# A change to a kernel

A Trainium2 kernel in raw Bass. Each change is traced through the code before it is run; then its result is given, and at the end why.

## The inputs

From the reference program:

~~~python
D_MODEL = 1024
BATCH = 1
SEQ = 1024
DEPTH = 1
MEM_LEN = 256
C_CONV = D_MODEL
CONV_WIDTH = 31
SB_HEADS = 16
SB_HEAD_DIM = D_MODEL // SB_HEADS
D_ATT = SB_HEADS * SB_HEAD_DIM
N_BRANCHES = 2
D_IN = 2 * C_CONV + 3 * D_ATT + N_BRANCHES * D_MODEL
Q_BLOCK = 128
XA_HEADS = 4
XA_HEAD_DIM = D_MODEL // XA_HEADS
PEER_HEADS = 8
PEER_KEYS = 128
PEER_EXPERTS = PEER_KEYS * PEER_KEYS
PEER_QDIM = 256
PEER_HALF = PEER_QDIM // 2
PEER_TOPK = 16
TOK_BLOCK = 128
EPS = 1e-6
kernel_name = "hybrid_conv_stickbreak_peer_block"
_drawn_inputs = setup_inputs
def setup_inputs(seed: int = 0) -> dict:
    key = jax.random.key(seed)
    ks = jax.random.split(key, 26)
    def nrm(k, shape, scale):
        return jax.random.normal(k, shape, jnp.float32) * scale
    def gain(k, shape):
        return 1.0 + 0.01 * jax.random.normal(k, shape, jnp.float32)
    L = DEPTH
    return {
        "x": nrm(ks[0], (BATCH, SEQ, D_MODEL), 1.0),
        "mem": nrm(ks[1], (BATCH, MEM_LEN, D_MODEL), 1.0),
        "norm_mix_g": gain(ks[2], (L, D_MODEL)),
        "w_in": nrm(ks[3], (L, D_MODEL, D_IN), D_MODEL ** -0.5),
        "b_gate": nrm(ks[4], (L, N_BRANCHES * D_MODEL), 0.1),
        "conv_dw_w": nrm(ks[5], (L, CONV_WIDTH, C_CONV), CONV_WIDTH ** -0.5),
        "conv_dw_b": nrm(ks[6], (L, C_CONV), 0.02),
        "conv_ln_g": gain(ks[7], (L, C_CONV)),
        "conv_ln_b": nrm(ks[8], (L, C_CONV), 0.02),
        "w_conv_out": nrm(ks[9], (L, C_CONV, D_MODEL), C_CONV ** -0.5),
        "w_attn_out": nrm(ks[10], (L, D_ATT, D_MODEL), D_ATT ** -0.5),
        "w_out": nrm(ks[11], (L, D_MODEL, D_MODEL), D_MODEL ** -0.5),
        "norm_xattn_g": gain(ks[12], (L, D_MODEL)),
        "norm_mem_g": gain(ks[13], (L, D_MODEL)),
        "w_xq": nrm(ks[14], (L, D_MODEL, D_MODEL), D_MODEL ** -0.5),
        "w_xkv": nrm(ks[15], (L, D_MODEL, 2 * D_MODEL), D_MODEL ** -0.5),
        "w_xo": nrm(ks[16], (L, D_MODEL, D_MODEL), D_MODEL ** -0.5),
        "norm_ffn_g": gain(ks[17], (L, D_MODEL)),
        "w_peer_q": nrm(ks[18], (L, D_MODEL, PEER_HEADS * PEER_QDIM), D_MODEL ** -0.5),
        "peer_sub_keys": nrm(ks[19], (L, 2, PEER_KEYS, PEER_HALF), PEER_HALF ** -0.5),
        "peer_u": nrm(ks[20], (L, PEER_EXPERTS, D_MODEL), D_MODEL ** -0.5),
        "peer_v": nrm(ks[21], (L, PEER_EXPERTS, D_MODEL), PEER_HEADS ** -0.5),
        "norm_final_g": gain(ks[22], (D_MODEL,)),
    }
def setup_inputs(seed=0):
    import zlib
    import numpy as np
    out = dict(_drawn_inputs(seed))
    spreads = {}
    factors = {'norm_mix_g': 4.025,
     'conv_ln_g': 5.307,
     'conv_ln_b': 3.843,
     'norm_xattn_g': 8.0,
     'norm_mem_g': 8.0,
     'norm_ffn_g': 26.352,
     'norm_final_g': 31.792}
    for name, (base, spread) in spreads.items():
        noise = np.random.default_rng([zlib.crc32(name.encode()), seed]).standard_normal(out[name].shape)
        drawn = base * np.exp(spread * noise) if base else spread * noise
        out[name] = __import__('jax').numpy.asarray(drawn.astype(out[name].dtype))
    for name, factor in factors.items():
        out[name] = (out[name] * factor).astype(out[name].dtype)
    return out
~~~

## The kernel

This version passes the check below. Parts that the changes do not touch are left out, as marked.

~~~python
from contextlib import ExitStack
import numpy as np
import concourse.bass as bass
from concourse import mybir
P = 128
D = 1024
T = 1024
M = 256
NC = D // P
NT = T // P
H = 512
TAPS = 31
PAD = TAPS - 1
PAIRS_PER_HEAD = 6
QUERY_AT = 3
TAIL_PAIRS = 5
# ... lines 17 to 19 left out
PH = 8
# ... lines 21 to 24 left out
GATE_SCALE = 32768.0
GT = 3
HALF = (384, 256)
TD = sum(HALF)
DENSE = (slice(0, HALF[0]), slice(HALF[0], TD))
ND = NT - GT
# ... lines 31 to 33 left out
SLOTS = 8
# ... lines 35 to 53 left out
    def sem(self, name, start=0):
        self.sems.append(self.nc.alloc_semaphore(name=f"{self.tag}_{name}"))
        if start:
            self.nc.gpsimd.sem_inc(self.sems[-1], start)
        return self.sems[-1]
# ... lines 59 to 82 left out
        nc.scalar.activation(self.rstd, self.rstd, ACT.Exp, scale=-0.5).then_inc(self.rooted, 1)
# ... lines 84 to 113 left out
def three_pass(nc, out, terms, first=True, last=True):
# ... lines 115 to 122 left out
        self.raw, self.hi, self.lo = buffers
        self.loaded = [m.sem(f"w_loaded{s}", start=16 * loads) for s in range(2)]
        self.hi_made, self.lo_made = m.sem("whi_made", start=ready), m.sem("wlo_made", start=ready)
# ... lines 126 to 128 left out
    def load(self, sync, stream, n, slot, first=False):
# ... lines 130 to 142 left out
def mixer_phase(nc, carry, front, wide, weights, y_total, gates, xT, gain, wstream, w_next, conv_w, y_out, attn_out, gate_out, gate_consts):
    with Phase(nc, "mix") as m:
# ... lines 145 to 292 left out
            def body(j, par, jj, more):
                nj, npar, njj = following(j, par, jj)
                for c in range(2, more):
                    n, _, slot = chunk(nj, npar, njj, c)
                    w.load(sync, wstream, n, slot)
                if not more:
                    next_stage()
                sync.wait_ge(conv_step, TAPS * j + TAPS)
                sync.dma_start(y_out[:, ds(j, 1), :], ybuf[:, par:par + 1, :]).then_inc(y_stored[par], 16)
                if not more:
                    sync.wait_ge(logit_stored[0], 33)
                    for s in range(2):
                        sync.dma_start(gates.gate[:, s], gate_out[:, 0, s]).then_inc(gates_loaded, 16)
                    for dst, src in zip((gates.gb, gates.lng, gates.lnb), gate_consts):
                        sync.dma_start(dst[:], src).then_inc(gates_loaded, 16)
                    sync.wait_ge(next_low, 2)
                    sync.dma_start(w.raw[:, 1], w_next[3]).then_inc(next_loaded[3], 16)
                if more:
                    store_logits(nj)
                if more:
                    sync.wait_ge(o_copied, 4 * j + 4 + 1)
                    sync.dma_start(attn_out[:, ds(j, 1), :], oT[:, par:par + 1, :]).then_inc(o_stored[par], 16)
# ... lines 315 to 322 left out
        def _(pool):
# ... lines 324 to 342 left out
            def body(j, par, jj, more):
                for i in range(NCELL):
                    if masked[i]:
                        for s in range(2):
                            mask(s, sp_raw, sp, sp_done, j, i)
                    low_part(pool, nc.gpsimd, j, 0, i)
                    for g in ends[i - 1] if i else ():
                        c, h = GROUPS[g]
                        if c != "turn" and h == 1 and c + 2 < more:
                            n, _, slot = chunk(*following(j, par, jj), c + 2)
                            w.split_low(pool, n, slot)
                    if masked[i]:
                        for s in range(2):
                            mask(s, wt_raw, wt, wt_done, j, i)
                    if not more and i in NEXT_AT:
                        n = NEXT_AT.index(i)
                        pool.wait_ge(next_high, n + 1)
                        nc.gpsimd.tensor_tensor(w.lo[:, n], w.raw[:, n], w.hi[:, n].bitcast(F32), ALU.subtract).then_inc(next_low, 1)
            pairs(pool, body)
        @block.scalar
        def _(act):
# ... lines 364 to 418 left out
            def body(j, par, jj, more):
                for i in range(NCELL):
                    a, n = col0[i], NCELL * j + i
                    for s in range(2):
                        act.wait_ge(sp_done[s], n + 1)
                        act.wait_ge(sp_used[s], n + 1)
                        nc.scalar.activation(sp_hi[:, s, a:H], sp[:, s, a:H], ACT.Copy).then_inc(sp_hi_made[s], 1)
                    if more and i:
                        for g in ends[i - 1]:
                            evict(*following(j, par, jj), g, more)
                    if not more and i in ATTN_HIGH_AT:
                        k = ATTN_HIGH_AT[i]
                        act.wait_ge(a_loaded[k % 2], 16 * (k // 2 + 1))
                        nc.scalar.activation(ahi[:, k], part[:, k % 2], ACT.Copy).then_inc(ahi_made, 1)
                    if not more and i in NEXT_AT:
                        slot = NEXT_AT.index(i)
                        act.wait_ge(next_loaded[slot], 16)
                        nc.scalar.activation(w.hi[:, slot], w.raw[:, slot], ACT.Copy).then_inc(next_high, 1)
                    if not more and i and closes[i - 1]:
                        outputs(j, par, jj, cells[i - 1][0], NCELL * j + i, more)
                    if more or i < NCELL - 1:
                        log_part(n + 1, col0[(i + 1) % NCELL])
                    for s in range(2):
                        act.wait_ge(lw_done[s], n + 1 + 1)
                        act.wait_ge(pv_done[s], n + 1)
                        ins = nc.scalar.activation(wt[:, s, a:H], lw[:, s, a:H], ACT.Exp)
                        ins.then_inc(wt_raw[s] if masked[i] else wt_done[s], 1)
                    if more and i and closes[i - 1]:
                        outputs(j, par, jj, cells[i - 1][0], NCELL * j + i, more)
                outputs(j, par, jj, 1, NCELL * j + NCELL, more)
# ... lines 449 to 463 left out
        def _(dve):
# ... lines 465 to 488 left out
            def qk_low(j, par, g):
# ... lines 490 to 492 left out
                high, low = ((q_hi, q_lo), (k_hi, k_lo))[c - 2]
# ... lines 494 to 536 left out
            def body(j, par, jj, more):
# ... lines 538 to 578 left out
        def _(pe):
            pe.wait_ge(const_made, 6)
            squares.sum(nc, pe, ones)
            def first_chunks():
# ... lines 583 to 586 left out
                for k in range(NC + 2):
                    for n, kk in ((0, k), (1, k - 2)):
# ... lines 589 to 591 left out
                        for h in range(2):
                            hs = slice(h * H, h * H + H)
                            mm = three_pass(nc, (gemm, zps)[n][:, h], [(w.hi[:, n, kk], w.lo[:, n, kk], hhi[:, kk, hs], hlo[:, kk, hs])],
                                            first=(kk == 0), last=(kk == NC - 1))
                            if kk == NC - 1:
                                mm.then_inc(group_done, 1)
            def project(j, par, jj, u):
# ... lines 599 to 610 left out
                n, _, slot = chunk(j, par, jj, c)
# ... lines 612 to 614 left out
                for k in range(k0, k0 + NC // 2):
                    mm = three_pass(nc, gemm[:, h], [(w.hi[:, slot, k], w.lo[:, slot, k], hhi[:, k, hs], hlo[:, k, hs])],
                                    first=(k == 0), last=(k == NC - 1))
# ... lines 618 to 660 left out
            def begin(n, k):
# ... lines 662 to 666 left out
                for h in range(2):
                    hs = slice(h * H, h * H + H)
                    three_pass(nc, carry[:, 2 * n + h], [(w.hi[:, n, k], w.lo[:, n, k], ahi[:, k, hs], alo[:, k, hs])],
                               first=(k == 0), last=False)
# ... lines 671 to 676 left out
            def body(j, par, jj, more):
                for i in range(NCELL):
                    for s in range(2):
                        if i < NCELL - 1:
                            z_cell(j, par, s, i + 1)
                        elif more:
                            z_cell(j + 1, 1 - par, s, 0)
                    for s in range(2):
                        add_own(j, s, i)
                    if more:
                        for u in halves(2 * i):
                            project(*following(j, par, jj), u)
                    if not more and i in BEGIN_AT:
                        begin(0, BEGIN_AT[i])
                    if not more and i == NCELL - 1:
                        begin(1, 0)
                    for s in range(2):
                        add_rest(j, s, i)
                    if more:
                        for u in halves(2 * i + 1):
                            project(*following(j, par, jj), u)
                    for s in range(2):
                        weigh(j, par, s, i, more)
                if not more:
                    for k in range(1, NC - 1):
                        begin(1, k)
# ... lines 703 to 713 left out
        self.hi, self.lo = [m.at(f"mem_{part}", [P, NC, M], F32R, at + 8192 * i) for i, part in enumerate(("hi", "lo"))]
# ... lines 715 to 718 left out
def merge_phase(nc, carry, front, wide, weights, y_total, gates, memory, xT, y_in, gate_in, wstream, half_out, x_out,
                memT, mem_gain, x_gain, w_next):
    with Phase(nc, "merge") as m:
# ... lines 722 to 750 left out
        product = m.sem("product")
# ... lines 752 to 769 left out
        def _(sync):
# ... lines 771 to 819 left out
        def _(pool):
            nc.gpsimd.memset(ones[:], 1.0).then_inc(ones_made, 1)
            pairs(pool, lambda n, i, s: w.split_low(pool, n, s), 1, NC + 1)
            def next_split_low(i):
                raw, high, low = next_w[i]
# ... lines 825 to 834 left out
        def _(pe):
            def chunk(n, s, xhi, xlo, made=None, between=None, k0=0):
                w.ready(pe, n)
                for h in range(2):
                    pe.wait_ge(bank_read, n * 2 + (h + 1))
                    hs = slice(h * H, h * H + H)
                    for k in range(k0, NC):
                        if made and h == 0:
                            pe.wait_ge(made, k + 1)
                        mm = three_pass(nc, banks[:, 2 * s + h], [(w.hi[:, s, k], w.lo[:, s, k], xhi[:, k, hs], xlo[:, k, hs])],
                                        first=(k == 0), last=(k == NC - 1))
# ... lines 846 to 876 left out
        def _(act):
# ... lines 878 to 915 left out
            def next_split_high(i):
                raw, high, _ = next_w[i]
# ... lines 918 to 945 left out
        def _(dve):
# ... lines 947 to 975 left out
            def scale(k0, k1):
# ... lines 977 to 979 left out
            def low(k0, k1):
                for k in range(k0, k1):
                    dve.wait_ge(zhi_made, k + 1)
                    nc.vector.tensor_tensor(zlo[:, k], xy[:, k], zhi[:, k].bitcast(F32), ALU.subtract).then_inc(zlo_made, 1)
# ... lines 984 to 1039 left out
def cross_attention_phase(nc, carry, front, wide, weights, memory, pairs, x_in, wstream, x_out, pairs_in, keysT, ffn_gain):
    with Phase(nc, "xattn") as m:
        HC = NC // XH
        MT = M // P
        S = NT // 2
        STEPS = XH * S
# ... lines 1046 to 1053 left out
        SLOTS = [(w.raw[:, 0], w.hi[:, 0], w.lo[:, 0], w.loaded[0]), (w.raw[:, 1], w.hi[:, 1], w.lo[:, 1], w.loaded[1]),
# ... lines 1055 to 1070 left out
        turned = m.ps("turned", [P, 2, MT, 2 * P])
# ... lines 1072 to 1092 left out
        def keys_high(act, n):
            raw, high, _, loaded = SLOTS[slot_of(n)]
            act.wait_ge(loaded, n // 3 * 16 + 16)
            nc.scalar.activation(high[:], raw[:], ACT.Copy).then_inc(w.hi_made, 1)
        def keys_low(eng, of, n):
            raw, high, low, _ = SLOTS[slot_of(n)]
# ... lines 1099 to 1101 left out
        def _(sync):
            sync.dma_start(x_in[:, NC - 1], xq[:, NC - 1]).then_inc(last_stored, 16)
            for n in range(4, KV + 2):
                raw, _, _, loaded = SLOTS[slot_of(n)]
# ... lines 1106 to 1127 left out
        def _(pool):
# ... lines 1129 to 1147 left out
        def _(pe):
# ... lines 1149 to 1159 left out
            for n in range(KV):
                w.ready(pe, n)
                pe.wait_ge(bank_read, n + 1)
                _, high, low, _ = SLOTS[slot_of(n)]
                for k in range(NC):
                    mm = three_pass(nc, gemm[:, n % 2, 0:M], [(high[:, k], low[:, k], mhi[:, k], mlo[:, k])],
                                    first=(k == 0), last=(k == NC - 1))
# ... lines 1167 to 1170 left out
            def project(n, slot, made=None):
                w.ready(pe, n)
                for h in range(2):
                    pe.wait_ge(bank_read, n * 2 + (h + 1 - KV))
                    hs = slice(h * H, h * H + H)
                    for k in range(NC):
                        if made and h == 0:
                            pe.wait_ge(made[0], made[1](k))
                        mm = three_pass(nc, gemm[:, h], [(w.hi[:, slot, k], w.lo[:, slot, k], hhi[:, k, hs], hlo[:, k, hs])],
                                        first=(k == 0), last=(k == NC - 1))
# ... lines 1181 to 1188 left out
            def turn(u):
# ... lines 1190 to 1230 left out
        def _(act):
# ... lines 1232 to 1234 left out
            def values(k):
                act.wait_ge(v_turned, k + 1)
                nc.scalar.activation(v[:, :, k * P:k * P + P], turned[:, k % 2, :, 0:P], ACT.Copy).then_inc(v_made, 1)
# ... lines 1238 to 1257 left out
            with act.Fori(NC, 3 * NC // 2) as i:
                for s in range(2):
                    n = i * 2 + s
                    for h in range(2):
                        act.wait_ge(group_done, n * 2 + (h + 1 - KV))
                        nc.scalar.activation(xq[:, ds(n - KV, 1), h * H:h * H + H].rearrange("p a t -> p (a t)"), gemm[:, h],
                                             ACT.Copy, scale=1.0 / 16).then_inc(bank_read, 1)
                    w.split_high(act, n + 2, i - 2, s)
            def copy_turned(u):
# ... lines 1267 to 1270 left out
                nc.scalar.activation(pT[:, :, 2 * s * P:2 * s * P + 2 * P], turned[:, u % 2], ACT.Copy).then_inc(pT_made, 1)
# ... lines 1272 to 1297 left out
            for k in range(NC):
# ... lines 1299 to 1304 left out
                if k == 1:
                    for g in range(4):
                        act.wait_ge(pair_loaded[g // 2], 16)
                        nc.scalar.activation(pairs.hi[:, g], pairs.raw[:, g], ACT.Copy).then_inc(pair_high, 1)
        @block.vector
        def _(dve):
# ... lines 1311 to 1315 left out
            def h_low(k):
                dve.wait_ge(hhi_made, k + 1)
                nc.vector.tensor_tensor(hlo[:, k], xq[:, k], hhi[:, k].bitcast(F32), ALU.subtract).then_inc(hlo_made, 1)
# ... lines 1319 to 1364 left out
            def sum_square(i):
# ... lines 1366 to 1369 left out
                nc.vector.tensor_tensor(x_total[:, hs], x_total[:, hs], sq[:, i % 2, 0:H], ALU.add).then_inc(x_summed, 1)
            for k in range(NC):
                for h in range(2):
                    x = xq[:, k, h * H:h * H + H]
                    dve.wait_ge(group_done, (3 * NC + k) * 2 + (h + 1 - KV))
                    nc.vector.tensor_tensor(x, x, gemm[:, h], ALU.add).then_inc(bank_read, 1)
# ... lines 1376 to 1378 left out
class PairBuffers:
    SIZE = 43 * 1024
    def __init__(self, m, at):
        KB = 1024
        self.at = at
        self.raw_low, self.raw = [m.at(name, [P, 4, D], dt, at + 48 * KB) for name, dt in (("raw_low", F32R), ("raw", F32))]
        self.hi = m.at("pair_hi", [P, 4, D], F32R, at + 64 * KB)
# ... lines 1386 to 1388 left out
class Picks:
    def __init__(self, m, at, front_at):
# ... lines 1391 to 1395 left out
        self.rows = [m.at(f"rows{t}", [P, PH * TOPK], U32, at + (5632, 7680, 34304)[t]) for t in range(GT)]
        kept_at = front_at + 16 * TD
        self.coef = m.at("coef", [P, GT, PH * TOPK], F32, kept_at)
        self.row = m.at("row", [P, GT, PH * TOPK], U32, kept_at + GT * PH * TOPK * 4)
        self.small_at = at + 101888
class TileProducts:
    def __init__(self, m, nc, pairs, h_hi, h_lo, out, pairs_in):
        self.nc, self.out, self.pairs_in = nc, out, pairs_in
        self.h_hi, self.h_lo = h_hi, h_lo
        m.sb("tiles", [P, 12 * 1024])
        assert (nc.sbuf_base + 31) // 32 * 32 == pairs.at + 48 * 1024
        m.sb("pairs", [P, pairs.SIZE // 4])
# ... lines 1408 to 1414 stand in the diff
    def dense(self, c):
        return self.out[:, c, 0:TD]
    def load(self, sync, x):
        sync.wait_ge(self.done, 2 * x - 6)
        sync.dma_start(self.raw[:, x % 4], self.pairs_in[x // 2, :, x % 2].rearrange("p c n -> p (c n)")
                       ).then_inc(self.loaded[x % 4], 16)
    def high(self, act, x, turn, s):
# ... lines 1422 to 1431 stand in the diff
        return (self.hi[:, s, kp], self.raw_low[:, s, kp], self.h_hi[:, b, k % 4, 0:width], self.h_lo[:, b, k % 4, 0:width])
    def first_pair(self, pe, made):
        for k in range(NC):
            pe.wait_ge(made, k + 1)
            for c in range(4):
# ... lines 1437 to 1445 stand in the diff
        mm.then_inc(self.done, 1)
    def take(self, act, n, x, c, h, kind):
        act.wait_ge(self.done, x * 2 + (h + 1))
        if h == 0:
            act.wait_ge(self.freed[c], n * 16 + 1)
        if kind is None:
            self.nc.scalar.activation(self.out[:, c, DENSE[h]], self.ps[:, 2 * c + h, 0:HALF[h]], ACT.Gelu_apprx_tanh
                                      ).then_inc(self.read, 1)
        else:
            self.nc.scalar.activation(self.out[:, c, h * H:h * H + H], self.ps[:, 2 * c + h], ACT.Copy).then_inc(self.read, 1)
def pair_kinds():
    kinds = [0]
    for hd in range(PH):
        for i in range(PAIRS_PER_HEAD):
            kinds.append(hd + 1 if i == QUERY_AT and hd < PH - 1 else None)
    return kinds + [None] * TAIL_PAIRS
def select_phase(nc, h_hi, h_lo, front, pairs, tiles, picks, tail_stored, x_out, pairs_in, a_out, x2t, u_stream, u_rows):
    with Phase(nc, "select") as m:
        K = TOPK
        KINDS = pair_kinds()
        N = len(KINDS)
# ... lines 1467 to 1473 left out
        res = front[:, 6144:9216].rearrange("p (r t h k) -> p r t h k", r=3, t=NT, h=PH)
# ... lines 1475 to 1477 left out
        pr = TileProducts(m, nc, pairs, h_hi, h_lo, out, pairs_in)
# ... lines 1479 to 1499 left out
        turned = scps[:].rearrange("p c (b x) n -> p (c b) (x n)", b=2)
# ... lines 1501 to 1529 left out
        PICKS = GT * K
        def heads(eng, body):
            body(0, True, False)
            with eng.Fori(1, PH - 1) as hd:
                body(hd, False, False)
            body(PH - 1, False, True)
        def pair_of(hd, i):
            return hd * PAIRS_PER_HEAD + (1 + i)
        def tile_of(hd, j):
            return hd * (2 * PAIRS_PER_HEAD) + (2 + j), hd * (PAIRS_PER_HEAD // 2) + (2 + j) // 4, (2 + j) % 4
        def kind_of(i, last):
            return 0 if i == QUERY_AT and not last else None
        @block.sync
        def _(sync):
            sync.dma_start(x_out[:, NC - 1], xT[:, NC - 1]).then_inc(x_stored, 16)
            u = 0
            for n, kind in enumerate(KINDS):
                for c in range(2):
                    x = 2 * n + c
                    if x + 4 < 2 * N:
                        pr.load(sync, x + 4)
# ... lines 1551 to 1553 left out
                    if n == N - 2 and c == 0:
                        sync.dma_start(tiles.raw[0][:], u_stream[0]).then_inc(ahead_loaded[0], 16)
                    if kind is None:
                        sync.wait_ge(pr.read, 2 * x + 2)
                        sync.dma_start(a_out[u], pr.dense(c)).then_inc(pr.freed[c] if n < N - 1 else tail_stored, 16)
                        u += 1
            sync.wait_ge(dotted, SLOTS + PH * PICKS)
            sync.dma_start(tiles.raw[1][:], u_stream[1]).then_inc(ahead_loaded[1], 16)
            for c in range(2):
                sync.wait_ge(pr.freed[c], 16 * (N - 1) + 1)
# ... lines 1564 to 1566 left out
        def _(pool):
            nc.gpsimd.iota(iota16[:], pattern=[[1, K]], base=0, channel_multiplier=0,
                           allow_small_or_imprecise_dtypes=True).then_inc(made, 1)
            nc.gpsimd.iota(fifteen[:].rearrange("p t k -> p (t k)"), pattern=[[0, NT * K]], base=K - 1, channel_multiplier=0).then_inc(made, 1)
            pool.wait_ge(x2t_stored, 16)
            def fetch(hd, k):
                t, j, s = k % GT, k // GT, k % SLOTS
                if k == 0:
                    pool.wait_ge(rows_made, hd * (2 * GT) + 2 * GT)
                pool.wait_ge(dotted, hd * PICKS + (k + 1))
# ... lines 1577 to 1589 stand in the diff
        @block.tensor
        def _(pe):
            for h in range(2):
                nc.tensor.matmul(pr.ps[:, h], ones[:], x_total[:, h * H:h * H + H], start=True, stop=True).then_inc(sum_done, 1)
            def cross(g, turned_sem, copied):
                if g >= 2:
                    pe.wait_ge(copied, g - 1)
                for k in range(NC):
# ... lines 1598 to 1603 left out
            pr.first_pair(pe, hlo_made)
# ... lines 1605 to 1607 left out
            def scores(n, hd):
                if isinstance(hd, int) and hd == 0:
# ... lines 1610 to 1612 left out
                for c in range(2):
                    pe.wait_ge(pr.read, n * 4 + (2 * c + 2))
                    for t in range(NT):
                        mm = nc.tensor.matmul(scps[:, c, t], out[:, c, TILE_AT[t]:TILE_AT[t] + P], keys[:, c], start=True, stop=True)
                    mm.then_inc(pr.freed[c], 16)
            def turn(g):
                r, b = g // 2, g % 2
                if g >= 4:
                    pe.wait_ge(high_read, g - 3)
                for x in range(HALF[b] // P):
                    mm = nc.tensor.transpose(turned[:, g % 4, x * P:x * P + P],
                                             res[:, r, HALF[0] // P * b + x].rearrange("p h k -> p (h k)"), ident[:])
# ... lines 1625 to 1634 stand in the diff
                            scores(pair_of(hd, QUERY_AT), hd + 1)
            heads(pe, body)
# ... lines 1637 to 1643 stand in the diff
                    for g in range(4):
                        turn(g)
                if j == 4:
                    pe.wait_ge(gate_made, PH + 1)
                    for g in range(4, 6):
                        turn(g)
        @block.scalar
        def _(act):
# ... lines 1652 to 1662 left out
            def tile(n, x, c, kind, following=None):
                for h in range(2):
                    pr.take(act, n, x, c, h, kind)
                if following:
                    pr.high(act, *following)
# ... lines 1668 to 1672 left out
            def copy_scores(hd):
                for c in range(2):
                    act.wait_ge(pr.freed[c], hd * (16 * PAIRS_PER_HEAD) + ((16 * (QUERY_AT + 1 - PAIRS_PER_HEAD)) + 17)
                                if not (isinstance(hd, int) and hd == 0) else 17)
# ... lines 1677 to 1681 left out
            def body(hd, first, last):
                for j in range(2 * PAIRS_PER_HEAD):
                    i = j // 2
                    x = tile_of(hd, j)[0]
                    if j == 0 and first:
                        copy_scores(0)
                    if j == 1 and not first:
                        exponent(hd - 1)
                    if j == 2 * QUERY_AT + 2 and not last:
                        copy_scores(hd + 1)
                    tile(pair_of(hd, i), x, j % 2, kind_of(i, last), tile_of(hd, j + 4))
            heads(act, body)
            def turned_high(g):
                r, b = g // 2, g % 2
                act.wait_ge(turn_done, g + 1)
                nc.scalar.activation(parts[:, r, DENSE[b]], turned[:, g % 4, 0:HALF[b]].unsqueeze(2).to_broadcast([P, HALF[b], 2]), ACT.Copy,
                                     scale=(1.0, 1.0, GATE_SCALE)[r]).then_inc(high_read, 1)
# ... lines 1699 to 1710 left out
            act.wait_ge(kept, PH)
            nc.scalar.activation(dots_of[:], dots_of[:], ACT.Gelu_apprx_tanh).then_inc(bent, 1)
            for i in range(2):
                act.wait_ge(ahead_loaded[i], 16)
                nc.scalar.activation(tiles.hi[i][:], tiles.raw[i][:], ACT.Copy).then_inc(tile_high, 1)
# ... lines 1716 to 1719 left out
        def _(dve):
# ... lines 1721 to 1728 left out
            def h_low(k):
                dve.wait_ge(hhi_made, k + 1)
                b = k // 4 * 2
                tt(h_lo[:, b:b + 2, k % 4], xT[:, k].rearrange("p (n t) -> p n t", n=2), h_hi[:, b:b + 2, k % 4].bitcast(F32),
                   ALU.subtract).then_inc(hlo_made, 1)
# ... lines 1734 to 1745 left out
            def gates(hd):
                dve.wait_ge(exp_made, hd + 1)
                nc.vector.tensor_reduce(total[:], expv[:], AX.X, ALU.add).then_inc(gate_step, 1)
# ... lines 1749 to 1766 left out
            def candidates():
                for at, row, rows, width in SECTIONS:
                    tt(cand[:, :, at:at + rows * width].rearrange("p t (a b) -> p t a b", b=width),
                       top[:, 0, :, row:row + rows].unsqueeze(3).to_broadcast([P, NT, rows, width]),
                       top[:, 1, :, 0:width].unsqueeze(2).to_broadcast([P, NT, rows, width]), ALU.add).then_inc(cand_made, 1)
# ... lines 1772 to 1784 left out
            def positions(hd):
                tt(shifted[:], best[:], best[:, :, 0:1].to_broadcast([P, NT, K]), ALU.subtract).then_inc(shift_made, 1)
# ... lines 1787 to 1796 left out
                nc.vector.tensor_scalar(rowf[:, 0], rowf[:, 0], -17.0, 0.0, ALU.add, ALU.max).then_inc(partf_made, 1)
# ... lines 1798 to 1817 left out
            def hits_halve(hd):
                dve.wait_ge(hit_step, hd * 4 + 2)
                tt(halved, hit[:, :, :, 0:8], hit[:, :, :, 8:16], ALU.add).then_inc(hit_step, 1)
            def hits_quarter(hd):
                dve.wait_ge(hit_step, hd * 4 + 3)
                tt(quartered, halved[:, :, :, 0:4], halved[:, :, :, 4:8], ALU.add).then_inc(hit_step, 1)
            def hits_sum(hd):
                dve.wait_ge(hit_step, hd * 4 + 4)
                nc.vector.tensor_reduce(res[:, 0:2, :, ds(hd, 1), :].rearrange("p r t a k -> p r t (a k)"),
                                        quartered.rearrange("p (r t) a b -> p r t a b", r=2), AX.X, ALU.add).then_inc(hit_summed, 1)
            def rows(hd):
                dve.wait_ge(hit_summed, hd + 2)
                for t in range(GT):
                    one, two = [res[:, c, ND + t, ds(hd, 1), :].rearrange("p a k -> p (a k)") for c in range(2)]
                    for dst in (row_now[:, t], picks.rows[t][:, ds(hd * K, K)]):
                        nc.vector.scalar_tensor_tensor(out=dst, in0=one, scalar=float(KEYS), in1=two, op0=ALU.mult, op1=ALU.add
                                                       ).then_inc(rows_made, 1)
            def dots(hd, a, b):
                for k in range(a, b):
                    t, j, s = k % GT, k // GT, k % SLOTS
                    dve.wait_ge(row_loaded[s], hd * (16 * PICKS // SLOTS) + (16 * (k // SLOTS) + 16))
                    nc.vector.scalar_tensor_tensor(out=picks.slots[s][:], in0=picks.slots[s][:], scalar=1.0, in1=picks.h[:, t],
                                                   op0=ALU.mult, op1=ALU.mult, accum_out=dot_now[:, t, j:j + 1]).then_inc(dotted, 1)
            def keep(hd):
                dve.wait_ge(dotted, hd * PICKS + (PICKS + SLOTS))
                nc.vector.tensor_copy(dots_of[:, :, ds(hd * K, K)], dot_now[:]).then_inc(kept, 1)
            def body(hd, first, last):
# ... lines 1845 to 1917 stand in the diff
                hs = DENSE[b]
# ... lines 1919 to 1929 stand in the diff
            turned_low(4)
            turned_low(5)
            dots(PH - 1, 8 * TAIL_PAIRS, PICKS)
            keep(PH - 1)
            dve.wait_ge(bent, 1)
            dve.wait_ge(gate_made, PH + 1)
            for t in range(GT):
                tt(picks.coef[:, t], dots_of[:, t], res[:, 2, ND + t].rearrange("p h k -> p (h k)"), ALU.mult).then_inc(coef_made, 1)
                nc.vector.tensor_copy(picks.row[:, t], picks.rows[t][:]).then_inc(coef_made, 1)
class FirstTiles:
    ROOM = 35 * 1024
    def __init__(self, m, at):
# ... lines 1942 to 1944 left out
        self.raw = [m.at(f"uraw{i}", [P, NC, P], F32, place) for i, place in enumerate(places)]
        self.hi = [m.at(f"uhi{i}", [P, NC, P], F32R, at + 16384 + 4096 * i) for i in range(2)]
class Experts1:
    def __init__(self, nc, m, tiles, h_hi, h_lo, u_stream, a_out, ps):
        self.nc, self.h_hi, self.h_lo, self.u_stream, self.a_out = nc, h_hi, h_lo, u_stream, a_out
        self.lo, self.raw, self.hi = tiles.lo, tiles.raw, tiles.hi
        self.out = [m.at(f"ugelu{i}", [P, HALF[0]], F32, tiles.at + (4096, 6144, 32768)[i]) for i in range(3)]
        self.ps = ps
        self.loaded = [m.sem(f"u_loaded{s}", start=16 if s < 2 else 0) for s in range(3)]
        self.hi_made, self.lo_made = m.sem("uhi_made", start=2), m.sem("ulo_made", start=1)
# ... lines 1955 to 1961 left out
    def store(self, sync, tile0, n, h):
        sync.wait_ge(self.gelu, 2 * n + h + 1)
        s = (2 * n + h) % 3
        sync.dma_start(self.a_out[tile0 + n, :, DENSE[h]], self.out[s][:, 0:HALF[h]]).then_inc(self.stored[s], 16)
    def split_high(self, act, n):
# ... lines 1967 to 1969 left out
        self.nc.scalar.activation(self.hi[n % 2][:], self.raw[n % 3][:], ACT.Copy).then_inc(self.hi_made, 1)
    def split_low(self, pool, n):
        pool.wait_ge(self.hi_made, n + 1)
        self.nc.gpsimd.tensor_tensor(self.lo[n % 3][:], self.raw[n % 3][:], self.hi[n % 2][:].bitcast(F32), ALU.subtract
                                     ).then_inc(self.lo_made, 1)
    def product(self, pe, n, h):
        pe.wait_ge(self.lo_made, n + 1)
        if n:
            pe.wait_ge(self.gelu, 2 * n + h - 1)
        mm = three_pass(self.nc, self.ps[:, h, 0:HALF[h]], [(self.hi[n % 2][:, k], self.lo[n % 3][:, k],
                                                             self.h_hi[:, k // 4 * 2 + h, k % 4, 0:HALF[h]],
                                                             self.h_lo[:, k // 4 * 2 + h, k % 4, 0:HALF[h]]) for k in range(NC)])
        mm.then_inc(self.done, 1)
    def activate(self, act, n, h):
        act.wait_ge(self.done, 2 * n + h + 1)
        s, before = (2 * n + h) % 3, (2 * n + h) // 3
        if before:
            act.wait_ge(self.stored[s], 16 * before)
        self.nc.scalar.activation(self.out[s][:, 0:HALF[h]], self.ps[:, h, 0:HALF[h]], ACT.Gelu_apprx_tanh).then_inc(self.gelu, 1)
def spread_value_phase(nc, h_hi, h_lo, tiles, picks, tail_stored, h_hi_at, front, front_at, u_stream, a_out, g_out, x_in, v_stream, final_gain, out,
                       v_rows, x2t, gain_rows, picked_out):
    with Phase(nc, "spread") as m:
        B = 16
        NB = B // 4
        STEPS = P // B
        N = ND * STEPS
# ... lines 1996 to 2005 left out
        m.sb("first", [P, tiles.ROOM // 4])
# ... lines 2007 to 2015 left out
        E = 4
        NG = KEYS // E
        NQ = 4
        QC = NC // NQ
# ... lines 2020 to 2036 left out
        def product_of(k, h):
            q, turn = k // QC, k % QC
# ... lines 2039 to 2076 left out
        def order(tt, half, step):
            first, between, rest = halves(tt)
# ... lines 2079 to 2087 left out
        def groups(eng, body, last, first=True):
# ... lines 2089 to 2112 left out
        def _(sync):
# ... lines 2114 to 2124 left out
            def beside(half):
                if half == -1:
                    sync.wait_ge(gated, 2 * N)
                    sync.wait_ge(one1_made, N)
                    sync.wait_ge(g_done, N * NB)
# ... lines 2130 to 2182 left out
        def _(pool):
# ... lines 2184 to 2189 left out
            def fetch(g, par, s):
                if s == 0:
                    pool.wait_ge(listed, g * 2 + 2)
                pool.wait_ge(picked, g * SV + (s + 1 + GT))
                pool.sem_inc(slot_held, 1)
                t, j = s % GT, s // GT
                nc.gpsimd.indirect_dma_start(v_slots[s][:], None, v_rows, bass.IndirectOffsetOnAxis(row_of[:, par, t, j:j + 1], 0)
                                             ).then_inc(row_loaded[s], 16)
            def body(g, par):
                opening = isinstance(g, int) and g == 0
                if opening:
                    pool.wait_ge(stored, 16 * NS * ND)
                    pool.wait_ge(ex.done, 2 * TILES)
                    pool.wait_ge(vhi_made, 3)
                    for s in range(3):
                        pool.wait_ge(ex.stored[s], 16 * (2 * TILES // 3))
                for s in range(SV):
                    fetch(g, par, s)
            groups(pool, body, body)
        @block.vector
        def _(dve):
# ... lines 2211 to 2218 left out
            for n in range(N):
# ... lines 2220 to 2225 left out
                high, low = pairwise(gate[b][:, 0]), pairwise(gate[b][:, 1])
# ... lines 2227 to 2239 left out
            def add(g, w):
# ... lines 2241 to 2253 left out
            def low(g, q):
                dve.wait_ge(vhi_made, g * NQ + (q + 1))
                split_low(nc.vector, vlo[q][:], vraw[:, q], vhi[:, q]).then_inc(vlo_made, 1)
# ... lines 2257 to 2261 left out
            def body(g, par, following=True):
                for w in range(SG):
                    if isinstance(g, int) and g == 0 and w % QG == 1:
                        dve.wait_ge(x_loaded[w // QG], 32)
                    if w % 2:
                        add(g, w)
                    for s in range(PICKED[w], PICKED[w + 1]):
                        weigh_pick(g, par, s)
                    if following and w % 3 == 0 and w // 3 < E:
                        weigh(g + 1, 1 - par, w // 3)
                    if following and w % 3 == 2 and w // 3 < E:
                        split(g + 1, 1 - par, w // 3)
                    if w == 4:
                        low(g, 3)
                    if following and w in LOWS:
                        low(g + 1, LOWS.index(w))
# ... lines 2278 to 2340 left out
        def _(pe):
# ... lines 2342 to 2357 left out
            def body(g, par):
                opening = isinstance(g, int) and g == 0
                for w in range(SG):
                    q, d, h = w // QG, w % 2, w // 2 % 2
                    if w % QG == 0:
                        pe.wait_ge(vhi_made, g * NQ + (q + 1))
                        pe.wait_ge(vlo_made, g * NQ + (q + 1))
                    if d:
                        pe.wait_ge(added, g * AG + (2 * q + h + 1))
                    hs, dp = token_half[h], slice(d * P, d * P + P)
                    for e in range(E):
                        if w == 0:
                            pe.wait_ge(ahi_made, g * E + (e + 1))
                            pe.wait_ge(alo_made, g * E + (e + 1))
                        mm = three_pass(nc, product_of(q * QC + d, h),
                                        [(vhi[:, q, e, dp], vlo[q][:, e, dp], ahi[par][:, e, hs], alo[par][:, e, hs])],
                                        first=(e == 0 and (d == 1 or (opening and (h == 0 or q % 2 == 0)))), last=(d == 1 and e == E - 1))
                    mm.then_inc(o_done, 1)
# ... lines 2376 to 2378 left out
            def last(g, par):
                for w in range(SG):
# ... lines 2381 to 2388 left out
                    for e in range(E):
# ... lines 2390 to 2392 left out
                        mm = three_pass(nc, product_of(k, h), [(vhi[:, q, e, dp], vlo[q][:, e, dp], ahi[par][:, e, token_half[h]],
                                                                alo[par][:, e, token_half[h]])],
                                        first=(d == 1 and e == 0), last=(e == E - 1 and (d == 1 or h == 0 or q % 2 == 1)))
# ... lines 2396 to 2402 left out
        def _(act_eng):
# ... lines 2404 to 2449 left out
            def body(g, par):
                list_picks(g, par)
                for e in range(E):
                    weighted_high(g, par, e)
                    if e > 0:
                        values(g, e - 1)
                values(g, NQ - 1)
# ... lines 2457 to 2478 left out
def build(nc, a, out, picked_out):
# ... lines 2480 to 2485 left out
    with ExitStack() as tensors:
# ... lines 2487 to 2503 left out
        h_hi, h_lo = [tensors.enter_context(nc.sbuf_tensor(name, [P, 4, 4, H], F32R)) for name in ("h_hi", "h_lo")]
# ... lines 2505 to 2563 left out
~~~

## The check

Each version is built for the chip and then run in the instruction-level simulator with its race detector on. The run must end, and the outputs must be finite and agree with the reference within bounds. A version can fail by a data race, a semaphore race, a deadlock, NaN or inf, wrong values, a read of memory that it has not written, or a refusal by the build. The simulator fills memory that was never written with NaN and refuses most reads of bytes that still belong to an earlier tile. The race detector takes semaphore waits and drains, with what follows from them, as order. Queue order serves between TensorE's matmuls and transposes, except in the row-tile case below; on another engine it does not order a compute instruction's write after an earlier compute instruction's read, whatever the distance. It also counts as data races, when nothing orders them, two engines on one PSUM bank and 32-partition quadrant, reads included; two matmuls from different row tiles of one tiling mode into one bank and quadrant; and two Pool instructions in which different Q7 cores both read or both write the same 16 partitions, the cores being counted from each operand's start partition. A wait on an engine's compute instruction covers its earlier compute instructions. Most reads of SBUF or PSUM bytes last written under another tensor's name are refused, padding included.

## Change 1, to the kernel above

~~~diff
--- before.py
+++ after.py
@@ -1408,7 +1408,8 @@
         self.raw_low, self.raw, self.hi = pairs.raw_low, pairs.raw, pairs.hi
         self.ps = m.ps("products", [P, 4, H])
         self.loaded = [m.sem(f"tile_loaded{s}", start=16) for s in range(4)]
-        self.hi_made, self.lo_made = m.sem("tile_hi_made", start=4), m.sem("tile_lo_made", start=4)
+        self.hi_made, self.turned = m.sem("tile_hi_made", start=4), m.sem("tile_turned", start=4)
+        self.low_loaded = [m.sem(f"tile_low_loaded{s}") for s in range(4)]
         self.done = m.sem("product_done")
         self.read = m.sem("product_read")
         self.freed = [m.sem(f"out_freed{c}", start=1) for c in range(2)]
@@ -1422,10 +1423,12 @@
         act.wait_ge(self.loaded[s], turn * 16 + 16)
         act.wait_ge(self.done, x * 2 - 6)
         self.nc.scalar.activation(self.hi[:, s], self.raw[:, s], ACT.Copy).then_inc(self.hi_made, 1)
-    def low(self, dve, x, s):
-        dve.wait_ge(self.hi_made, x + 1)
-        self.nc.vector.tensor_tensor(self.raw_low[:, s], self.raw[:, s], self.hi[:, s].bitcast(F32), ALU.subtract
-                                     ).then_inc(self.lo_made, 1)
+        act.wait_ge(self.hi_made, x + 1)
+        self.nc.scalar.activation(self.raw_low[:, s], self.hi[:, s].bitcast(F32), ACT.Copy, scale=-1.0).then_inc(self.turned, 1)
+    def low(self, pool, x):
+        pool.wait_ge(self.turned, x + 1)
+        self.nc.gpsimd.dma_start(self.raw_low[:, x % 4], self.pairs_in[x // 2, :, x % 2].rearrange("p c n -> p (c n)").bitcast(F32R),
+                                 accum_op=ALU.add).then_inc(self.low_loaded[x % 4], 16)
     def term(self, s, h, k, width):
         kp = slice(k * P, k * P + P)
         b = k // 4 * 2 + h
@@ -1437,9 +1440,9 @@
                 mm = three_pass(self.nc, self.ps[:, c], [self.term(c // 2, c % 2, k, H)], first=(k == 0), last=(k == NC - 1))
                 if k == NC - 1:
                     mm.then_inc(self.done, 1)
-    def product(self, pe, x, s, h, width):
+    def product(self, pe, x, turn, s, h, width):
         if h == 0:
-            pe.wait_ge(self.lo_made, x + 1)
+            pe.wait_ge(self.low_loaded[s], turn * 16 + (16 if s >= 2 else 0))
         pe.wait_ge(self.read, x * 2 + (h - 3))
         bank = 2 * (s % 2) + h
         mm = three_pass(self.nc, self.ps[:, bank, 0:width], [self.term(s, h, k, width) for k in range(NC)])
@@ -1577,13 +1580,20 @@
                 pool.sem_inc(slot_held, 1)
                 nc.gpsimd.indirect_dma_start(picks.slots[s][:], None, u_rows,
                                              bass.IndirectOffsetOnAxis(row_now[:, t, j:j + 1], 0)).then_inc(row_loaded[s], 16)
+            FETCHED = (0, 8, 12, 16, 20, 24, 28, 32, 36, 40, 44, 48, 48)
             def body(hd, first, last):
-                if not first:
-                    for k in range(PICKS):
-                        fetch(hd - 1, k)
-            heads(pool, body)
-            for k in range(PICKS):
-                fetch(PH - 1, k)
+                for j in range(2 * PAIRS_PER_HEAD):
+                    if not first or j >= 2:
+                        pr.low(pool, tile_of(hd, j)[0])
+                    if not first:
+                        for k in range(FETCHED[j], FETCHED[j + 1]):
+                            fetch(hd - 1, k)
+            for hd in range(PH):
+                body(hd, hd == 0, hd == PH - 1)
+            for j in range(2 * TAIL_PAIRS):
+                pr.low(pool, 2 * (N - TAIL_PAIRS) + j)
+                for k in range(5 * j, min(5 * j + 5, PICKS)):
+                    fetch(PH - 1, k)
             pool.wait_ge(tile_high, 1)
             nc.gpsimd.tensor_tensor(tiles.lo[0][:], tiles.raw[0][:], tiles.hi[0][:].bitcast(F32), ALU.subtract
                                     ).then_inc(tile_low, 1)
@@ -1625,10 +1635,10 @@
                 mm.then_inc(turn_done, 1)
             def body(hd, first, last):
                 for j in range(2 * PAIRS_PER_HEAD):
-                    x, _, s = tile_of(hd, j)
+                    x, turn_of, s = tile_of(hd, j)
                     i = j // 2
                     for h in range(2):
-                        pr.product(pe, x, s, h, HALF[h] if kind_of(i, last) is None else H)
+                        pr.product(pe, x, turn_of, s, h, HALF[h] if kind_of(i, last) is None else H)
                         if h == 0 and j == 0 and first:
                             scores(0, 0)
                         if h == 0 and j == 2 * QUERY_AT + 2 and not last:
@@ -1637,7 +1647,7 @@
             for j in range(2 * TAIL_PAIRS):
                 x = 2 * (N - TAIL_PAIRS) + j
                 for h in range(2):
-                    pr.product(pe, x, x % 4, h, HALF[h])
+                    pr.product(pe, x, x // 4, x % 4, h, HALF[h])
                 if j == 2:
                     pe.wait_ge(sc_made, 2 * PH)
                     pe.wait_ge(hit_summed, PH + 1)
@@ -1845,73 +1855,58 @@
                 def some(a, b):
                     if not first:
                         dots(hd - 1, a, b)
-                def low(j):
-                    if not first or j >= 2:
-                        x, _, s = tile_of(hd, j)
-                        pr.low(dve, x, s)
                 alone(dve, sc_made, hd * 2 + 2)
                 first_best(0, 16)
                 alone(dve, first8, hd * NU + NU)
                 find_and_cut(0, 8)
                 some(0, 3)
-                low(0)
                 find_and_cut(8, 16)
                 alone(dve, cut8, hd * NU + NU)
                 some(3, 6)
-                low(1)
                 second_best(0, 16)
                 some(6, 9)
                 alone(dve, last8, hd * NU + NU)
                 find_second(0, 8)
                 some(9, 12)
-                low(2)
                 find_second(8, 16)
                 dve.wait_ge(index8, hd * NU + NU)
                 alone(dve, index16, hd * NU + NU + 1)
                 some(12, 15)
-                low(3)
                 candidates()
                 some(15, 18)
                 nc.vector.tensor_copy(idxf[:], idx[:]).then_inc(idxf_made, 1)
                 alone(dve, cand_made, hd * len(SECTIONS) + len(SECTIONS))
                 some(18, 21)
-                low(4)
                 candidate_best(0, 8)
                 some(21, 24)
                 alone(dve, cfirst8, hd * NT + NT)
                 candidate_cut(0, 4)
                 some(24, 27)
-                low(5)
                 candidate_cut(4, 8)
                 some(27, 30)
-                low(6)
                 if not first:
                     gates(hd - 1)
                 alone(dve, ccut8, hd * NT + NT)
                 candidate_second(0, 8)
                 some(30, 33)
-                low(7)
                 alone(dve, clast8, hd * NT + NT)
                 candidate_find(0, 8)
                 some(33, 36)
-                low(8)
                 positions(hd)
                 hits(hd)
                 some(36, 39)
                 hits_index(hd)
                 some(39, 42)
-                low(9)
                 hits_halve(hd)
                 some(42, 45)
-                low(10)
                 hits_quarter(hd)
                 some(45, 48)
-                low(11)
                 hits_sum(hd)
                 if not first:
                     keep(hd - 1)
                 rows(hd)
-            heads(dve, body)
+            for hd in range(PH):
+                body(hd, hd == 0, hd == PH - 1)
             def turned_low(g):
                 b = g % 2
                 dve.wait_ge(high_read, g + 1)
@@ -1919,11 +1914,7 @@
                 nc.vector.scalar_tensor_tensor(out=parts[:, 3, hs], in0=turned[:, g % 4, 0:HALF[b]].unsqueeze(2).to_broadcast([P, HALF[b], 2]),
                                                scalar=GATE_SCALE, in1=parts[:, 2, hs], op0=ALU.mult, op1=ALU.subtract
                                                ).then_inc(low_read, 1)
-            def tail_low(j):
-                x = 2 * (N - TAIL_PAIRS) + j
-                pr.low(dve, x, x % 4)
             for j in range(2 * TAIL_PAIRS):
-                tail_low(j)
                 dots(PH - 1, 4 * j, 4 * j + 4)
                 if j == 1:
                     gates(PH - 1)
~~~

### Trace

Step 1. The hunks in order.
- `TileProducts.__init__`: `lo_made` goes. `turned` (start 4) and four semaphores `low_loaded[s]` (no start) come in.
- `high`: ScalarE adds a second pass, writing `-hi` into `raw_low[:, s]` and counting `turned`. `low` moves from VectorE to a Pool DMA that adds the source into `raw_low[:, x % 4]` and raises `low_loaded[x % 4]` by 16.
- `product`: new argument `turn`; its wait moves to `low_loaded[s]` at `turn * 16 + (16 if s >= 2 else 0)`.
- Pool body: one `pr.low` per tile, with row fetches spread by `FETCHED`; the loop over heads is unrolled in Python.
- PE body: passes `turn_of`; the tail passes `x // 4`.
- VectorE body: the twelve `low(j)` calls go and the loop is unrolled; `tail_low` goes.

Step 2. Arithmetic of the low part. `raw` and `raw_low` both sit at `at + 48 * KB`, 4 x D each, so they are one region under two names. `high` copies `raw` to `hi`, then after `hi_made` reaches `x + 1` writes `raw_low = -hi`. The DMA then adds the same `pairs_in` block, giving raw - hi. The source is `pairs_in[x // 2, :, x % 2]`, the same slice that `load` uses, so the value is right.
The ScalarE write follows the ScalarE read of `raw` through the `hi_made` wait. With start 4 and one increment per `high`, x = 4 brings `hi_made` to 5, and the wait asks for 5. That closes.

Step 3. Operand legality of the DMA. An accumulating DMA is SWDGE only by the Trainium skill's DMA page, and this one is issued from `nc.gpsimd`. Source and destination are both F32R after the bitcast, so no cast arises. The same page warns that an accumulate reads its destination and writes it later, so another access beside it must be ordered. `pool.wait_ge(self.turned, x + 1)` orders it after the `-hi` write: `turned` starts at 4, x = 4 makes it 5, and the wait is 5. What the PE waits for comes next.

Step 4. Which tiles get a DMA low part? In the Pool body the guard is `if not first or j >= 2`. `tile_of(hd, j)` gives `x = 12*hd + 2 + j`, `turn = 3*hd + (2 + j)//4`, `s = (2 + j) % 4`.
- hd = 0, j = 0 and 1: x = 2, 3, skipped.
- hd = 0, j = 2: x = 4, slot 0. j = 3: x = 5, slot 1. j = 4: x = 6, slot 2. j = 5: x = 7, slot 3.
Tiles 0 to 3 are therefore never given a DMA here. This matches the old `lo_made` start of 4 and the `turned` and `hi_made` starts of 4: their low parts are made before this phase.
So `low_loaded[0]` gets its first 16 from x = 4, `low_loaded[1]` from x = 5, `low_loaded[2]` from x = 6, `low_loaded[3]` from x = 7. In every slot the tile of turn t needs t increments, that is `16 * t`.

Step 5. What does `product` ask for? `turn * 16 + (16 if s >= 2 else 0)`.
- x = 4 (turn 1, s = 0): 16, which the DMA of x = 4 supplies.
- x = 5 (turn 1, s = 1): 16, supplied by x = 5.
- x = 2 (turn 0, s = 2): 0 + 16 = 16. Step 4 shows that the first 16 on `low_loaded[2]` comes from x = 6.
- x = 6 (turn 1, s = 2): 32, while only x = 6 has counted, for 16.
The question is whether slots 2 and 3 have a head start that makes the extra 16 right.

Step 6. The start value. `self.low_loaded = [m.sem(f"tile_low_loaded{s}") for s in range(4)]`, and `def sem(self, name, start=0)` raises the semaphore only `if start:`. All four begin at 0. The name is new in this diff, so unchanged lines that are left out cannot raise it. The only increment is the one in `low`.

Step 7. Can x = 6 be lowered before product x = 2 runs, so that the wait is met late rather than never? Follow its chain.
- `first_pair` increments `done` once for each of four `c` at `k == NC - 1`, so `done` is 4 for tiles 0 and 1.
- The PE body then starts with j = 0: `pr.product(pe, 2, 0, 2, 0, ...)`, whose first line is the wait on `low_loaded[2] >= 16`.
- `load(x = 6)` waits `done >= 2*6 - 6 = 6`. `high(6)` also waits `done >= 6`.
- `done` 5 and 6 come from product x = 2, halves 0 and 1, which stand behind the wait.
Thus `raw[:, 2]` is not reloaded, `high(6)` does not run, `turned` stays at 6 (4 plus x = 4 and 5), and the Pool's `low(6)` waits for 7. `low_loaded[2]` stays 0. The cycle is closed: PE waits for Pool, Pool for ScalarE, ScalarE and sync for PE.

Step 8. Who else could free it? ScalarE's `tile` for x = 2 waits in `take` on `done >= 5`, so ScalarE itself is stuck. That also bears on steps 4 and 7: `tile(..., tile_of(hd, j + 4))` passes an x four ahead, so the first in-body `high` is x = 6, following the take of x = 2. The `high` for x = 4 and 5 must sit in lines left out; it is not needed for the verdict, since neither tile feeds slot 2.

Step 9. The remaining places. Fetch counts: `FETCHED` runs from 0 to 48 over twelve steps and PICKS is 3 * 16 = 48, so each pick is fetched once; the tail takes 5 at a time, capped at 48. The tail's `x // 4` and `x % 4` agree with the body's `turn` and `s`. With `lo_made` gone, the shown waits on it are all replaced. Reloading of a slot is held by `done`, which follows the PE's use, so no new overlap of accumulate and load appears.

Step 10. Weighing. The extra 16 for slots 2 and 3 counts DMAs for tiles 2 and 3 that the Pool guard skips. It blocks the PE at its first product after `first_pair`, on every schedule, before outputs exist. No race in the printed lines precedes it. The expected failure is a hang, with the PE waiting on `low_loaded[2]`.

Verdict before the run: it deadlocks (chance of passing: 4 in 100).

### Result

The version deadlocked.

~~~text
DeadlockException: Deadlock detected!
simulate(): machine quiescent with 5 timeline(s) still parked — deadlock:
  Core 0: ACT waits for SP, SP waits for PE, PE waits for PL, PL waits for ACT.
  The program has branches, so an instruction said to be still to come may never run.
  Core 0: ACT is stuck at I-16984 (EventSemaphore, just before kernel.py:1688): select_out_freed0 (Sem113) is 1 and must be >= 17. SP I-11664 (DMACopy, kernel.py:1561) would add 16, but comes 1 instruction after I-11662, where SP is stuck; 47 more instructions would add to it.
  Core 0: SP is stuck at I-11662 (DMACopy, kernel.py:1420): select_product_done (Sem111) is 4 and must be >= 6. PE I-14385 (Matmult, kernel.py:118) would add 1, but comes 24 instructions after I-14361, where PE is stuck; 91 more instructions would add to it.
  Core 0: PE is stuck at I-14361 (EventSemaphore, just before kernel.py:116): select_tile_low_loaded2 (Sem109) is 0 and must be >= 16. PL I-12066 (DMACopy, kernel.py:1430) would add 16, but PL is stuck at it; 25 more instructions would add to it.
  Core 0: PL is stuck at I-12066 (DMACopy, kernel.py:1430): select_tile_turned (Sem106) is 6 and must be >= 7. ACT I-16998 (Activation, kernel.py:1427) would add 1, but comes 10 instructions after I-16984, where ACT is stuck; 41 more instructions would add to it.
  Core 0: DVE is stuck at I-17738 (EventSemaphore, just before kernel.py:1766): select_sc_made (Sem136) is 0 and must be >= 2. ACT I-16985 (Activation, kernel.py:1688) would add 1, but comes 1 instruction after I-16984, where ACT is stuck; 5 more instructions would add to it.
~~~

## Trying a fix

Step 6 found this fault, and step 7 its cycle. In the message, `select_tile_low_loaded2` is 0 and PE needs 16; `select_tile_turned` is 6 and PL needs 7; `select_product_done` is 4 and SP needs 6. Slots 2 and 3 need a start of 16.

~~~diff
--- before.py
+++ after.py
@@ -1410,5 +1410,5 @@
         self.loaded = [m.sem(f"tile_loaded{s}", start=16) for s in range(4)]
         self.hi_made, self.turned = m.sem("tile_hi_made", start=4), m.sem("tile_turned", start=4)
-        self.low_loaded = [m.sem(f"tile_low_loaded{s}") for s in range(4)]
+        self.low_loaded = [m.sem(f"tile_low_loaded{s}", start=16 if s >= 2 else 0) for s in range(4)]
         self.done = m.sem("product_done")
         self.read = m.sem("product_read")
~~~

Tiles 2 and 3 now find 16. Tile 6 waits for 32, which is the start plus its own DMA, and each later turn adds 16 in both places; slots 0 and 1 stay right. Reloads remain behind `done`. The remaining risk is a fault hidden by the early hang: the Pool's order of `low` and `fetch` against the left-out waits of ScalarE and VectorE, or a race around the accumulating DMA. The printed dependencies show neither. Chance of passing: 77 in 100.

The patched version stopped with an error in the simulator.

~~~text
RuntimeError: Attempt to update semaphore #109 select_tile_low_loaded2 in software dma but it must start at 0 and instead its value is 16
~~~

### A second try, on top of the first

The deadlock's cause was read rightly, but the first patch fell short: it supplied the missing 16 in a place where it is not allowed. The new message says that semaphore #109, `select_tile_low_loaded2`, is updated in software DMA and must start at 0, while its value is 16. That 16 is the `start=16 if s >= 2 else 0` of the first patch. The updating DMA is the Pool's `accum_op=ALU.add` transfer in `low`, first made on slot 2 for x = 6. So all four semaphores must start at 0, and the wait in `product` must count only real DMAs. Tile x has turn t, and tiles 0 to 3 get none, so t DMAs stand behind it: `turn * 16` in every slot. Tiles 2 and 3, of turn 0, need no wait; the extra 16 was the slip.

~~~diff
--- before.py
+++ after.py
@@ -1410,5 +1410,5 @@
         self.loaded = [m.sem(f"tile_loaded{s}", start=16) for s in range(4)]
         self.hi_made, self.turned = m.sem("tile_hi_made", start=4), m.sem("tile_turned", start=4)
-        self.low_loaded = [m.sem(f"tile_low_loaded{s}", start=16 if s >= 2 else 0) for s in range(4)]
+        self.low_loaded = [m.sem(f"tile_low_loaded{s}") for s in range(4)]
         self.done = m.sem("product_done")
         self.read = m.sem("product_read")
@@ -1442,6 +1442,6 @@
                     mm.then_inc(self.done, 1)
     def product(self, pe, x, turn, s, h, width):
-        if h == 0:
-            pe.wait_ge(self.low_loaded[s], turn * 16 + (16 if s >= 2 else 0))
+        if h == 0 and not (isinstance(turn, int) and turn == 0):
+            pe.wait_ge(self.low_loaded[s], turn * 16)
         pe.wait_ge(self.read, x * 2 + (h - 3))
         bank = 2 * (s % 2) + h
~~~

Tile 6 now asks for 16 and tile 10 for 32, as their own DMAs supply; slots 0 and 1 are unchanged. The last tile, 107 in turn 26, asks for 416, reached by 26 DMAs. Tiles 2 and 3 proceed without a wait, on low parts made earlier. Every semaphore meets its software DMA at 0. What remains is a fault beyond the first tiles, in the interleaving of `low` and `fetch` or in a race that neither run reached. Chance of passing: 80 in 100.

The patched version passed the check.

The run confirms the count of `turn * 16` for the whole phase; it was not run on a chip. The guard drops a wait for 0, so neither order nor overlap is lost. "Slots 2 and 3 need a start of 16" in the first try is false: a software DMA's semaphore must start at 0. "on low parts made earlier" rests on left-out lines. No other printed place needs mending.

## Why change 1 failed

A wait may count only what can arrive, and a wait above that never ends. This comes from the code; the skill page on hangs names unsatisfiable semaphore waits as a cause, so a chip would hang too (not run).

Before the change `lo_made`, started at 4, was one count over all tiles and covered tiles 0 to 3. That head start cannot move to the new semaphores: the skill's DMA page wants a DMA's semaphore at 0 at its first use, and the simulator enforces this for the software DMA.

The trace in hindsight. The verdict before the run was right. Steps 4 to 7 decided it and hold.

Step 8 is false in "waits in `take` on `done >= 5`, so ScalarE itself is stuck": ScalarE stops earlier, in `copy_scores(0)`, on `freed[0]`. The cycle still closes, because `scores(0, 0)` stands behind PE's wait. The doubt in step 8 about `high` for x = 4 and 5 is settled: the value of `turned` shows that both ran.

Step 4's "their low parts are made before this phase" rests on the start values; the lines that make them are not printed. The patched version passed without a wait for tiles 2 and 3, which fits.

Step 3 is false in "so no cast arises": the DMA page it cites says that a float32r source is read as float32, so a float32r destination always casts. A cast needs SWDGE, and `nc.gpsimd` issues this DMA, so the step's conclusion that the DMA is legal stands.

To carry over. When a per-slot DMA semaphore replaces one running count, list for each slot which tile first increments it and compare that, with the semaphore's start value, against the first wait. Tiles that skip the producer must not be counted in the wait's offset unless the semaphore's start value covers them, and a software DMA's semaphore cannot be given a head start to make up for them.
